# A change to a kernel

A Trainium2 kernel in raw Bass for eight cores. Each change is traced through the code before it is run; then its result is given, and at the end why.

## The inputs

From the reference program:

~~~python
D_MODEL = 1024
BATCH = 16
SEQ = 2048
DEPTH = 2
EPS = 1e-6
POOL_WINDOWS = (2, 4, 8, 16)
POOL_GROUPS = 4
POOL_DH = D_MODEL // 8
POOL_WIDTH = POOL_GROUPS * POOL_DH
CONV_WIDTH = D_MODEL // 2
CONV_K = 3
AB_IN = POOL_WIDTH + 3 * CONV_WIDTH
AB_OUT = POOL_WIDTH + CONV_WIDTH
SGU_CHUNK = 128
SGU_GROUPS = 4
SGU_DH = D_MODEL // 8
SGU_WIDTH = SGU_GROUPS * SGU_DH
SB_HEADS = 8
SB_DH = 64
SB_WIDTH = SB_HEADS * SB_DH
SB_BLOCK = 128
CD_IN = 2 * SGU_WIDTH + 3 * SB_WIDTH
CD_OUT = SGU_WIDTH + SB_WIDTH
D_FF = 4 * D_MODEL
N_AB = (DEPTH + 1) // 2
N_CD = DEPTH // 2
kernel_name = 'hybrid_pool_conv_sgu_stickbreak_trunk'
def setup_inputs(seed: int = 0) -> dict:
    key = jax.random.key(seed)
    ks = jax.random.split(key, 20)
    nrm = jax.random.normal
    f32 = jnp.float32
    res_scale = 1.0 / math.sqrt(2 * DEPTH)
    return {
        'x': nrm(ks[0], (BATCH, SEQ, D_MODEL), f32),
        'mix_norm_g': 1.0 + 0.01 * nrm(ks[1], (DEPTH, D_MODEL), f32),
        'mlp_norm_g': 1.0 + 0.01 * nrm(ks[2], (DEPTH, D_MODEL), f32),
        'ab_w_in': nrm(ks[3], (N_AB, D_MODEL, AB_IN), f32) * D_MODEL ** -0.5,
        'pool_w': nrm(ks[4], (N_AB, POOL_GROUPS, POOL_DH, POOL_DH), f32) * POOL_DH ** -0.5,
        'pool_scale': 1.0 + 0.02 * nrm(ks[5], (N_AB, POOL_GROUPS, POOL_DH), f32),
        'conv_w': nrm(ks[6], (N_AB, CONV_K, CONV_WIDTH), f32) * CONV_K ** -0.5,
        'conv_b': 0.01 * nrm(ks[7], (N_AB, CONV_WIDTH), f32),
        'ab_w_out': nrm(ks[8], (N_AB, AB_OUT, D_MODEL), f32) * AB_OUT ** -0.5 * res_scale,
        'cd_w_in': nrm(ks[9], (N_CD, D_MODEL, CD_IN), f32) * D_MODEL ** -0.5,
        'sgu_norm_g': 1.0 + 0.01 * nrm(ks[10], (N_CD, SGU_WIDTH), f32),
        'sgu_norm_b': 0.01 * nrm(ks[11], (N_CD, SGU_WIDTH), f32),
        'sgu_w': nrm(ks[12], (N_CD, SGU_GROUPS, SGU_CHUNK, SGU_CHUNK), f32) * SGU_CHUNK ** -0.5,
        'sgu_b': 1.0 + 0.01 * nrm(ks[13], (N_CD, SGU_GROUPS, SGU_CHUNK), f32),
        'cd_w_out': nrm(ks[14], (N_CD, CD_OUT, D_MODEL), f32) * CD_OUT ** -0.5 * res_scale,
        'mlp_w1': nrm(ks[15], (DEPTH, D_MODEL, D_FF), f32) * D_MODEL ** -0.5,
        'mlp_w2': nrm(ks[16], (DEPTH, D_FF, D_MODEL), f32) * D_FF ** -0.5 * res_scale,
        'final_norm_g': 1.0 + 0.01 * nrm(ks[17], (D_MODEL,), f32),
    }
~~~

## The kernel

This version passes the check below. Parts that the changes do not touch are left out, as marked.

~~~python
import contextlib
import numpy as np
import concourse.bass as bass
import concourse.mybir as mybir
from concourse.bass_utils import run_bass_kernel_spmd
F32 = mybir.dt.float32
BF16 = mybir.dt.bfloat16
AF = mybir.ActivationFunctionType
ALU = mybir.AluOpType
AXX = mybir.AxisListType.X
NCORES = 8
SEQ = 2048
# ... lines 13 to 23 left out
MM = 0.2158
# ... lines 25 to 36 stand in the diff
        self.n = 0
# ... lines 38 to 53 left out
    def wait_ge(self, sig, *key):
        v = sig.at(*key)
        if v > self.met.get(sig.name, 0):
            self.met[sig.name] = v
            self.e.wait_ge(sig.sem, v)
def in_time(lines):
    due = []
# ... lines 61 to 78 left out
def _prep_weights(inp):
# ... lines 80 to 86 left out
    def mlp_blocks(l):
        w1 = inp["mlp_w1"][l]
# ... lines 89 to 113 left out
def _prep_new(inp):
    def col(v, n):
        return v.reshape(n, 128).T
    cf = np.zeros((128, 144), np.float32)
# ... lines 118 to 134 left out
    cb = np.concatenate([inp["pool_w"][0].transpose(1, 0, 2).reshape(128, 512), floor.reshape(128, 512)],
                        axis=1).astype(np.float32)
    return dict(ncf=cf, bsb=bsb, ncb=cb)
class Stage:
    def __init__(self, kind, s, p, l=0, part=0):
        self.kind, self.s, self.p, self.l, self.part = kind, s, p, l, part
        self.key = (kind, s, p, l, part)
        self.first = s == 0 and p == 0
        self.steps = []
        self.bank = {}
        self.at = {}
        self.t0 = self.t1 = 0.0
        self.pos = 0
        self.off = {}
        self.seven = False
    def end(self, *tag):
        return self.at[tag][1]
    def last(self):
        return self.steps[-1][0]
# ... lines 154 to 173 stand in the diff
         ("out", 0, 1, 0), ("l1", 1, 0, 0), ("att", 1, 0, 0),
# ... lines 175 to 181 stand in the diff
        for p in range(4):
            for kind, s, l, part in ORDER:
                if kind != "att" or p >= 2:
                    self.stages.append(Stage(kind, s, p, l, part))
# ... lines 186 to 191 stand in the diff
            if st.kind == "att":
                st.t0 = t + 30.0
                st.t1 = t = st.t0 + ATT_STEP * 4 * sum(self.chunks(st.p, i) for i in range(8)) + 30.0
# ... lines 195 to 204 left out
    def get(self, kind, s, p, l=0, part=0):
        return self.by[kind, s, p, l, part]
    def chunks(self, p, i):
        return ((p - 2) * 8 + i) // 2 + 1
    def fill(self, st):
# ... lines 210 to 221 stand in the diff
            st.seven = later and SEVEN["up"]
            if st.seven:
                steps += [(x, 4) for x in seven_order(8, True)]
# ... lines 225 to 232 left out
        elif st.kind == "l1":
            st.seven = later and SEVEN["qk"]
            steps += [(("v", n), 8) for n in range(8)]
            if st.seven:
                steps += [(x, 4) for x in seven_order(4, True)]
            else:
# ... lines 239 to 260 stand in the diff
        if st.kind == "up":
            if st.seven:
                return [(x, 1, None) for x, n in st.steps]
# ... lines 264 to 283 left out
        st.slots = col
# ... lines 285 to 294 left out
class Kernel:
# ... lines 296 to 300 left out
        self.plan = Plan()
# ... lines 302 to 310 left out
        for st in self.plan.stages:
# ... lines 312 to 323 left out
        self.free = {}
# ... lines 325 to 338 left out
    def memory(self):
        new = self.sb
        self.off = 16512
# ... lines 342 to 345 left out
        self.mx = [new("mix%d" % i, [128, 2, 8, 512], BF16) for i in range(2)]
# ... lines 347 to 350 left out
        self.cf = new("cfs", [128, 144], F32)
        self.R = new("R", [128, 4, 128], F32)
        self.cb = new("cbs", [128, 1024], BF16)
        self.wmt = new("wmt", [128, 512], BF16)
        self.ones = new("ones", [128, 128], BF16)
# ... lines 356 to 374 left out
        self.PA = new("PA", [128, 1040], F32, o + 4096)
# ... lines 376 to 383 stand in the diff
        self.keep, self.C, self.A, self.sq, self.stg, self.none, self.carry = [], [], [], [], [], [], []
# ... lines 385 to 394 left out
        h0, h1, x0, x1, m0 = at["h0"], at["h1"], at["xn0"], at["xn1"], at["mix0"]
# ... lines 396 to 406 left out
        st, nc = self.stack, self.nc
# ... lines 408 to 411 left out
        self.ae, self.an = sig("ae"), sig("an")
        self.de, self.dt, self.dw, self.dn, self.da = sig("de"), sig("dt"), sig("dw"), sig("dn"), sig("da")
# ... lines 414 to 427 left out
    def bank(self, i):
        return self.psum[i // 2][:, (i % 2) * 512:(i % 2) * 512 + 512]
# ... lines 430 to 438 left out
    def landed(self, e, pos, n=1):
# ... lines 440 to 455 left out
    def norms(self, units):
# ... lines 457 to 473 stand in the diff
            o = get("out", 0, p, 1)
            out.append((1, p, "in1", o.t0, o.t1 - o.t0))
# ... lines 476 to 479 left out
            out.append((0, p, "fin", d.t0 + 2.0, 60.0))
            d = get("down", 1, p, 1, 1)
# ... lines 482 to 488 stand in the diff
    def piecewise(self, s, p, which):
# ... lines 490 to 496 stand in the diff
    def unit_time(self, s, p, u):
        l, o = (0, 1) if s == 0 else (1, 0)
        a, b = self.plan.get("up", o, p, l, 0), self.plan.get("down" if s == 0 else "up", o, p, l, 1)
        t0, t1 = a.t0 + AT_FROM, b.t0 + (b.t1 - b.t0) * AT_UPTO[s]
        return t0 + (t1 - t0) * u / 32
    def steps_all(self, s, p):
        t = self.plan.get("att", s, p).t0
        n = 0
        for u in range(32):
            a, i = u // 8, u % 8
            for k in range(self.plan.chunks(p, i)):
                yield n, u, a, i, k, (p - 2) * 8 + i - 1 - 2 * k, t
# ... lines 509 to 519 stand in the diff
            if what == "xb":
                e.wait_ge(self.de, "gc", q, p, j, 1)
            elif what == "a":
                e.wait_ge(self.de, "pb", q, p, g)
                if p % 2 == 0:
                    e.wait_ge(self.pw, "pah", q, p, g)
            elif what == "x":
                e.wait_ge(self.de, "pb", q, p, g)
            elif what == "pr":
                e.wait_ge(self.ae, "y", q, p, j)
                e.wait_ge(self.de, "cv", q, p, j)
# ... lines 531 to 541 stand in the diff
            self.over(e, "down", s, p, l, 0)
        elif (s, l) == (0, 0):
            if j < 8:
                self.conv_room(e, 1, p, 4, "xb")
# ... lines 546 to 552 stand in the diff
        else:
# ... lines 554 to 602 left out
    def xn_room(self, e, s, p, which):
        if which == "in":
            if p > 0:
                for t in range(2):
# ... lines 607 to 613 stand in the diff
                    self.stores_over(e, 0)
# ... lines 615 to 625 left out
    def sent(self, e, s, p, t, c):
        e.wait_ge(self.tl[c] if self.tail(s, p, "fin") else self.ol[s][t * 4 + c % 4], s, p, t, c)
    def tok_room(self, e, st):
        s, p, l = st.s, st.p, st.l
# ... lines 630 to 636 stand in the diff
                e.wait_ge(self.hs[i], 1 - s, p)
# ... lines 638 to 647 left out
    def sums_over(self, e, st):
        if later_stage(self.plan, st).seven:
            for i in range(3):
                e.wait_ge(self.cst[i], "end", st.key)
# ... lines 652 to 673 left out
        elif which in ("m0", "m1"):
# ... lines 675 to 678 left out
        st = self.plan.get("l1", s, p)
# ... lines 680 to 683 left out
    def mixed(self, e, st, t):
        s, p = st.s, st.p
        if st.l == 0:
            e.wait_ge(self.ae, "pl", s, p, 0, t)
            e.wait_ge(self.de, "gb", s, p, 3, t)
        else:
            e.wait_ge(self.da, "gt", s, p, t, 3)
            if p < 2:
                e.wait_ge(self.da, "av", s, p, 3, t)
            else:
                e.wait_ge(self.da, "ava", s, p, 3, t)
# ... lines 695 to 707 left out
    def bank_free(self, pe, b):
        for sig, key in self.free.get(b, ()):
            pe.wait_ge(sig, *key)
    def pe_main(self, pe, units):
        for st in self.plan.stages:
# ... lines 713 to 718 left out
            elif st.kind == "up":
                yield from (self.pe_up7(pe, st) if st.seven else self.pe_up(pe, st))
            elif st.kind == "down":
# ... lines 722 to 733 stand in the diff
            self.done_with(pos, 2, st.at[tag][1], self.mm, st.key, tag)
    def pe_l0(self, pe, st):
        s, p = st.s, st.p
        x = self.xn[s]
        for tag, m in st.steps:
            what, i, t = tag
# ... lines 740 to 746 stand in the diff
                    pe.wait_ge(self.dn, "ap", s, p, "in", t, k)
# ... lines 748 to 754 left out
            self.free[b] = [(self.ae if what in ("xb", "a") else self.de, (what, s, p, i, t))]
    def pe_out(self, pe, st):
        x = self.operand(st)
# ... lines 758 to 765 stand in the diff
        for tag, m in st.steps:
# ... lines 767 to 776 left out
        for g, prod in seven_order(groups, True):
# ... lines 778 to 816 left out
        up = self.plan.get("up", st.s, st.p, st.l, st.part)
# ... lines 818 to 835 left out
        up = self.plan.get("up", st.s, st.p, st.l, st.part)
        ops = self.sums(st)
        for g, prod in seven_order(4, False):
# ... lines 839 to 873 left out
    def pe_l1(self, pe, st):
        s, p = st.s, st.p
        x = self.xn[s]
        for tag, m in st.steps:
            what = tag[0]
# ... lines 879 to 903 left out
    def pe_norm(self, pe, s, p, which, start, length):
# ... lines 905 to 920 stand in the diff
        for t in range(2):
            yield start + (t + 0.45) * L
            pe.wait_ge(self.dn, "sum", s, p, which, t)
            self.bank_free(pe, SIDE)
            i = pe.e.matmul(self.bank(SIDE), lhsT=self.ones[:], rhs=x[:, t, 0, :], start=True, stop=True)
            i.then_inc(*self.sm.up("ss", s, p, which, t))
# ... lines 927 to 933 stand in the diff
            for c in range(8):
                if st.seven:
                    tag = (c // 2, {(0, 0): 2, (0, 1): 4, (1, 0): 3, (1, 1): 7}[t, c % 2])
# ... lines 937 to 954 stand in the diff
                yield self.gate_time(s, p, t, g)
                pe.wait_ge(self.de, "sv", s, p, 4 * t + 3)
# ... lines 957 to 964 left out
    def pe_scores(self, pe, s, p):
        mx = self.mx[0]
        for u in range(32):
# ... lines 968 to 977 left out
            m0 = max(p * 8, gi - 1) - p * 8
# ... lines 979 to 1017 left out
        mx = self.mx[0]
        b = self.bank(SIDE)
        for n, u, a, i, k, lo, due in self.steps_all(s, p):
# ... lines 1021 to 1067 left out
        st = self.plan.get("l1", 0, 0)
# ... lines 1069 to 1073 left out
        self.free[SIDE] = [(self.dn, ("R",))]
# ... lines 1075 to 1080 left out
        self.free[SIDE] = [(self.dn, ("vmax",))]
# ... lines 1082 to 1103 left out
        for st in self.plan.stages:
# ... lines 1105 to 1114 left out
    def act_l0(self, act, st):
        s, p = st.s, st.p
        for tag, m in st.steps:
            what, i, t = tag
# ... lines 1119 to 1122 left out
            self.conv_room(act, s, p, i, what)
            c = t * 512
            out = self.XB[:, c:c + 512] if what == "xb" else self.PA[:, 16 + c:528 + c]
# ... lines 1126 to 1137 stand in the diff
        for g in (3, 2, 1, 0):
            for t in range(2):
# ... lines 1140 to 1146 stand in the diff
        act.wait_ge(self.ae, "relu", st.key, j, t)
        act.e.activation(out=self.hid[j // 8][:, t, j % 8, :], in_=self.bank(b),
                         func=AF.Square).then_inc(*self.ae.up("up", st.key, j, t))
# ... lines 1150 to 1201 left out
    def act_l1(self, act, st):
        s, p = st.s, st.p
        for tag, m in st.steps:
            what = tag[0]
# ... lines 1206 to 1226 left out
            else:
# ... lines 1228 to 1237 left out
                elif prod == 5:
# ... lines 1239 to 1242 left out
                    self.copy(act, self.cq[g % 2][:], b).then_inc(*self.ae.up("f5", st.key, g))
                else:
# ... lines 1245 to 1247 left out
                    self.copy(act, self.qk_out(g, j, t), b).then_inc(*self.ae.up("qk", s, p, g, j, t))
    def act_norm(self, act, s, p, which, start, length):
        h, x = self.h[s], self.xn[s]
        L = length / 2
# ... lines 1252 to 1258 stand in the diff
                act.e.activation(out=x[:, t, c, :], in_=h[:, t, c, :],
                                 func=AF.Square).then_inc(*self.an.up("sq", s, p, which, t, c))
                if last:
# ... lines 1262 to 1268 stand in the diff
        for t in range(2):
            for q in range(2):
                yield start + (t + 0.14 * q) * L
# ... lines 1272 to 1276 left out
                                 func=AF.Square).then_inc(*self.an.up("sq", s, p, which, t, q))
# ... lines 1278 to 1286 stand in the diff
        m = self.ms[t]
        act.wait_ge(self.cl[4], "cf")
# ... lines 1289 to 1292 left out
        act.e.activation(out=m[:], in_=self.bank(b), func=AF.Ln, scale=1.0 / D,
                         bias=self.cf[:, 60:61]).then_inc(*self.an.up("ln", s, p, which, t))
        act.wait_ge(self.an, "ln", s, p, which, t)
        act.e.activation(out=m[:], in_=m[:], func=AF.Exp, scale=-0.5).then_inc(*self.an.up("rs", s, p, which, t))
    def act_keep(self, act, s, p):
        z2 = self.psum[ZBANKS[0] // 2][:].rearrange("p (b n) -> p b n", b=2)
        for u in range(32):
# ... lines 1300 to 1307 left out
            act.e.activation(out=k2[:, :, c0:256], in_=z2[:, :, c0:256], func=AF.Sigmoid,
                             scale=-0.125).then_inc(*self.an.up("keep", s, p, u))
# ... lines 1310 to 1321 left out
    def act_attend(self, act, s, p):
        z2 = self.psum[ZBANKS[0] // 2][:].rearrange("p (b n) -> p b n", b=2)
        for n, u, a, i, k, lo, due in self.steps_all(s, p):
# ... lines 1325 to 1332 left out
            act.e.activation(out=k2[:, :, c0:256], in_=z2[:, :, c0:256], func=AF.Sigmoid,
                             scale=-0.125).then_inc(*self.an.up("keepa", s, p, n))
    def act_bound(self, act):
        st = self.plan.get("l1", 0, 0)
# ... lines 1337 to 1348 left out
        for st in self.plan.stages:
# ... lines 1350 to 1371 left out
        for st in self.plan.stages:
# ... lines 1373 to 1384 left out
    def dve_l0(self, dve, st):
        s, p = st.s, st.p
        mx = self.mx[s]
        for tag, m in st.steps:
            what, i, t = tag
# ... lines 1390 to 1394 left out
            if what == "gc":
                dve.wait_ge(self.ae, "xb", s, p, i, t)
                self.conv_room(dve, s, p, i, "pr")
                out, other = self.PR[:, 2 + c:514 + c], self.XB[:, c:c + 512]
# ... lines 1399 to 1418 stand in the diff
            yield self.pool_time(s, p, g) - 3.0
# ... lines 1420 to 1425 left out
            if p % 2 == 0:
                pooled.then_inc(*self.de.up("pb1", s, p, g))
                dve.e.tensor_tensor(out=tmp[:, 16:32], in0=src[:, 16:32], in1=self.cf[:, 80 + g * 16:96 + g * 16],
                                    op=ALU.mult).then_inc(*self.de.up("pb2", s, p, g))
                dve.wait_ge(self.de, "pb2", s, p, g)
                dve.e.tensor_tensor(out=self.pb[:, 0:16], in0=tmp[:, 16:32], in1=self.PA[:, 16:32],
                                    op=ALU.subtract).then_inc(*self.de.up("pb", s, p, g))
            else:
                pooled.then_inc(*self.de.up("pb", s, p, g))
# ... lines 1435 to 1437 left out
    def dve_add(self, dve, st):
# ... lines 1439 to 1445 stand in the diff
    def dve_add7(self, dve, st):
# ... lines 1447 to 1500 left out
        st = self.plan.get("l1", s, p)
# ... lines 1502 to 1521 left out
                dve.e.tensor_scalar(out=self.vnb[:, m, :], in0=self.bank(st.bank["sv", m]), scalar1=self.st6[:, m, 6:7],
                                    scalar2=self.st6[:, m, 7:8], op0=ALU.subtract,
                                    op1=ALU.mult).then_inc(*self.de.up("sv", s, p, m))
# ... lines 1525 to 1529 left out
    def dve_gates(self, dve, s, p):
        mx = self.mx[0]
        for t in range(2):
            for g in range(4):
                yield self.gate_time(s, p, t, g) + 0.5
                dve.wait_ge(self.sm, "gt", s, p, t, g)
                dve.wait_ge(self.ae, "u", s, p, g, t)
# ... lines 1537 to 1539 left out
                dve.e.scalar_tensor_tensor(out=b3, in0=b3, scalar=self.cf[:, 61 + g:62 + g],
                                           in1=self.R[:, g:g + 1, :].broadcast_to([128, 4, 128]), op0=ALU.mult,
                                           op1=ALU.add).then_inc(*self.da.up("gb", s, p, t, g))
                dve.wait_ge(self.da, "gb", s, p, t, g)
                dve.e.tensor_tensor(out=mx[:, t, g, :], in0=ba, in1=mx[:, t, g, :],
                                    op=ALU.mult).then_inc(*self.da.up("gt", s, p, t, g))
    def dve_norm(self, dve, s, p, which, start, length):
        h, x = self.h[s], self.xn[s]
        col = {"in": 0, "m0": 8, "in1": 16, "m1": 24, "fin": 32}[which]
# ... lines 1549 to 1556 stand in the diff
            if not fine:
                yield t0 + 0.28 * L
# ... lines 1559 to 1584 left out
    def dve_inputs(self, dve, st):
        s, p = st.s, st.p
        x, T = self.xn[s], self.TT
        which, n, t3 = ("in1", 2, self.hid[0][:, 0, 0:4, :]) if st.kind == "l1" else ("m%d" % st.l, st.l, x[:, 1, 0:4, :])
        start, length = next(y[3:] for y in self.norms((p,)) if y[:3] == (s, p, which))
        t0 = start + length
# ... lines 1591 to 1594 left out
        dve.e.tensor_tensor(out=T[:, 0], in0=lo1, in1=lo0, op=ALU.subtract).then_inc(*self.dt.up("t1", s, p, n))
# ... lines 1596 to 1606 left out
        get = self.plan.get
# ... lines 1608 to 1630 left out
        up = self.plan.get("up", st.s, st.p, st.l, st.part)
        lo, hi = self.hid
        a, b, d = self.tok[st.l, st.s, st.part]
        after = self.plan.get("out", 1, st.p, 1).t0 + 2.0 if (st.l, st.s, st.part) == (1, 0, 1) else 0.0
# ... lines 1635 to 1716 left out
        keep, C, A = self.keep[s][0], self.C[s][0], self.A[s][0]
# ... lines 1718 to 1722 left out
        for n, u, a, i, k, lo, due in self.steps_all(s, p):
# ... lines 1724 to 1812 left out
    def weight_sums(self, e, st):
        sig = self.pg if self.on_pool(st) else self.dw
        pairs = [(2 * g, 2 * g + 1) for g in range({"up": 8, "down": 4, "l1": 4}[st.kind])]
        for g, (c1, c2) in enumerate(pairs):
            if st.kind == "down":
                n, when = 2, st.end(c2, 0)
                A11, A12, A21, A22 = (st.pos + st.off[c, k] for c in (c1, c2) for k in range(2))
                tok = self.tok[st.l, 0, st.part]
            else:
                n = 1
                x, y = (("q", g), ("k", g)) if st.kind == "l1" else (c1, c2)
                when = st.end(*(("k", g, 0) if st.kind == "l1" else (c2, 0)))
# ... lines 1825 to 1846 left out
    def stage_room(self, e, st):
# ... lines 1848 to 1859 left out
        else:
# ... lines 1861 to 1867 stand in the diff
                    e.wait_ge(self.hs[i], 1, 0)
# ... lines 1869 to 1884 left out
    def pool_ring(self, pool, units):
        plan = self.plan
        n = 0
        for i, (pos, width, st, name, src) in enumerate(plan.pieces):
# ... lines 1889 to 1911 left out
                data = self.wblk[src]
# ... lines 1913 to 1919 stand in the diff
                pool.e.memset(self.PR[:, 0:2], 0.0).then_inc(*self.pw.up("pr", s, p, i))
            else:
                pool.wait_ge(self.pw, "prh", s, p - 1, i)
                pool.e.tensor_copy(out=self.PR[:, 0:2], in_=self.prh[s][:, i, :]).then_inc(*self.pw.up("pr", s, p, i))
            if p % 2 == 0:
                yield st.end("gc", i, 1) + 1.3
                pool.wait_ge(self.de, "gc", s, p, i, 1)
                pool.e.tensor_copy(out=self.prh[s][:, i, :], in_=self.PR[:, 1024:1026]).then_inc(*self.pw.up("prh", s, p, i))
# ... lines 1928 to 1934 stand in the diff
            if p % 2 == 0:
# ... lines 1936 to 1940 left out
            pool.wait_ge(self.ae, "a", s, p, i, 0)
            pool.wait_ge(self.ae, "a", s, p, i, 1)
# ... lines 1943 to 1957 left out
        st = self.plan.get("l1", s, p)
# ... lines 1959 to 1992 left out
        for st in self.plan.stages:
# ... lines 1994 to 2005 left out
    def sp_setup(self, sp):
        yield -100.0
        sp.e.dma_start(out=self.cf[:], in_=self.ncf_d).then_inc(*self.cl[4].up("cf"))
# ... lines 2009 to 2011 left out
    def sp_x(self, sp, s, p):
        get = self.plan.get
        if p == 0:
            start = -90.0 if s == 0 else 3.0
# ... lines 2016 to 2026 stand in the diff
                    sp.wait_ge(self.dn, "ap", 0, 0, "in", 1, 7)
                if p > 0:
                    sp.wait_ge(self.dn, "ap", s, p - 1, "fin", t, c + n - 1)
# ... lines 2030 to 2035 left out
# ... lines 2036 to 2044 stand in the diff
# ... lines 2045 to 2048 left out
    def send(self, e, s, p, t, c):
        e.wait_ge(self.dn, "ap", s, p, "fin", t, c)
# ... lines 2051 to 2057 left out
        get = self.plan.get
# ... lines 2059 to 2087 left out
        t0 = m.t1 + 1.0
# ... lines 2089 to 2133 left out
        for n, u, a, i, k, lo, due in self.steps_all(s, p):
# ... lines 2135 to 2167 left out
        if st.kind in ("out", "up"):
# ... lines 2169 to 2176 left out
        groups = {"up": 8, "down": 4, "l1": 4}[st.kind]
# ... lines 2178 to 2259 left out
~~~

## The check

Each version is built for the chip and then run in the instruction-level simulator with its race detector on. The run must end, and the outputs must be finite and agree with the reference within bounds. A version can fail by a data race, a semaphore race, a deadlock, NaN or inf, wrong values, a read of memory that it has not written, or a refusal by the build. The simulator fills memory that was never written with NaN and refuses most reads of bytes that still belong to an earlier tile.

## Change 1, to the kernel above

~~~diff
--- before.py
+++ after.py
@@ -25,12 +25,14 @@
 ZBANKS = (4, 5)
 SIDE = 6
 SEVEN = {"up": False, "down": True, "qk": True}
-PARTS = ((0,), (1, 2, 3))
+L0_STEPS = (("a", 0), ("xb", 0), ("gc", 0), ("a", 1), ("xb", 1), ("gc", 1), ("gb", 0), ("a", 2), ("xb", 2), ("gc", 2),
+            ("gb", 1), ("a", 3), ("xb", 3), ("gc", 3), ("gb", 2), ("gb", 3))
 POOL_LAG, POOL_STEP = 7.0, 2.2
 GATE_LAG, GATE_STEP = 3.0, 2.4
 AT_FROM, AT_UPTO = 24.0, (0.5, 0.6)
 PV_LAG = 13.0
 ATT_STEP = 12.0
+OUT_LAG = 4.0
 class Sig:
     def __init__(self, name, sem, step, table, final):
         self.name, self.sem, self.step, self.table, self.final = name, sem, step, table, final
@@ -154,20 +156,18 @@
 def seven_order(groups, ahead):
     out = [(0, 1)] if ahead else []
     for g in range(groups):
-        if ahead:
-            out += [(g, 5), (g, 6)]
-        else:
-            out += [(g, 1), (g, 5)]
+        last = g + 1 == groups
+        out += [(g, 5), (g, 6)] if ahead else [(g, 1), (g, 5)]
         if g:
             out.append((g - 1, 4))
-        out += [(g, 2), (g, 3)] if ahead else [(g, 6), (g, 2), (g, 3)]
-        if ahead and g + 1 < groups:
-            out.append((g + 1, 1))
-        out.append((g, 7))
+        if ahead:
+            out += [(g, 7), (g, 2), (g, 3)] if last else [(g, 2), (g, 3), (g + 1, 1), (g, 7)]
+        else:
+            out += [(g, 6), (g, 2), (g, 7), (g, 3)]
     return out + [(groups - 1, 4)]
 def weight_set(st):
     return (st.kind, st.l, st.part)
-ORDER = (("l0", 0, 0, 0), ("l0", 0, 0, 1), ("l0", 1, 0, 0), ("out", 0, 0, 0), ("l0", 1, 0, 1),
+ORDER = (("l0", 0, 0, 0), ("out", 0, 0, 0), ("l0", 1, 0, 0),
          ("up", 0, 0, 0), ("down", 0, 0, 0), ("up", 0, 0, 1), ("down", 0, 0, 1),
          ("out", 1, 0, 0), ("l1", 0, 0, 0), ("att", 0, 0, 0),
          ("up", 1, 0, 0), ("down", 1, 0, 0), ("up", 1, 0, 1), ("down", 1, 0, 1),
@@ -175,7 +175,7 @@
          ("up", 0, 1, 0), ("down", 0, 1, 0), ("up", 0, 1, 1), ("out", 1, 1, 0), ("down", 0, 1, 1),
          ("up", 1, 1, 0), ("down", 1, 1, 0), ("up", 1, 1, 1), ("down", 1, 1, 1))
 MAIN = (0, 1, 2, 3, 7)
-WIDE = (0, 1, 2, 3, 7, 4, 5)
+POOL_BANKS = (SIDE, 4)
 class Plan:
     def __init__(self):
         self.stages = []
@@ -186,6 +186,7 @@
         self.by = {st.key: st for st in self.stages}
         self.pieces = []
         self.piece_at = {}
+        self.banks = [0, 1, 2, 3, 7, 4, 5]
         pos = 0
         t = 0.0
         for st in self.stages:
@@ -210,12 +211,7 @@
         steps = st.steps
         later = not st.first
         if st.kind == "l0":
-            if st.s == 1 and st.part == 0:
-                steps += [((what, 0, t), 8) for t in range(2) for what in ("xb", "gc", "a")] + [(("gb", 0, t), 8) for t in range(2)]
-            else:
-                for i in PARTS[st.part]:
-                    for what in ("xb", "gc", "a", "gb"):
-                        steps += [((what, i, t), 8) for t in range(2)]
+            steps += [((what, i, t), 8) for what, i in L0_STEPS for t in range(2)]
         elif st.kind == "out":
             steps += [((c, t), 8) for c in range(8) for t in range(2)]
         elif st.kind == "up":
@@ -239,22 +235,28 @@
                 steps += [((what, a, t), 8) for a in range(4) for what in "qk" for t in range(2)]
             steps += [(("sv", n), 8) for n in range(8)]
             steps += [(("u", g, t), 8) for g in range(4) for t in range(2)]
-        banks = WIDE if st.kind in ("l0", "l1") else MAIN
-        n = 0
+        wide = st.kind != "up" and st.kind != "down"
+        old = [b for b in self.banks if wide or b in MAIN]
+        if st.kind == "l0":
+            old.remove(POOL_BANKS[1])
+        A, B, C = (old[0], old[3]), (old[1], old[4]), old[2]
+        if st.kind == "down":
+            A, B = (old[0], old[0]), (old[1], old[3])
         for tag, m in steps:
-            if st.seven and len(tag) == 2 and tag[0] not in ("v", "sv"):
+            if st.seven and tag[0] not in ("v", "sv", "u"):
                 g, prod = tag
-                if st.kind == "down":
-                    st.bank[tag] = {1: 0, 2: 0, 5: 1, 3: 1}.get(prod, 2 + g % 2)
-                else:
-                    st.bank[tag] = {1: g % 2, 2: g % 2, 5: 2, 3: 2}.get(prod, (3, 7)[g % 2])
-                    n = 5
-            else:
-                st.bank[tag] = banks[n % len(banks)]
-                n += 1
+                b = A[g % 2] if prod in (1, 2) else C if prod in (5, 3) else B[g % 2]
+            else:
+                b = old[0]
+            st.bank[tag] = b
+            for order in (old, self.banks):
+                order.remove(b)
+                order.append(b)
+            if tag == ("v", 7):
+                A, B, C = (old[0], old[3]), (old[1], old[4]), old[2]
     def blocks(self, st):
         if st.kind == "l0":
-            return [((what, i), 2, 4 * i + k) for i in PARTS[st.part] for k, what in enumerate(("xb", "gc", "a", "gb"))]
+            return [((what, i), 2, 4 * i + ("xb", "gc", "a", "gb").index(what)) for what, i in L0_STEPS]
         if st.kind == "out":
             return [(c, 2, (B_OUT1 if st.l else B_OUT0) + c) for c in range(8)]
         base = B_MLP1 if st.l else B_MLP0
@@ -376,8 +378,8 @@
         self.X1 = new("X1", [128, 1040], F32, o + 8256)
         self.X2 = new("X2", [128, 1040], F32, o + 12416)
         self.PR = new("PR", [128, 1032], F32, o + 16576)
-        self.Y = new("Y", [128, 1024], F32, o + 20704)
-        self.pb = new("pb", [128, 1024], BF16, o + 24800)
+        self.Y = [new("Y%d" % i, [128, 1024], F32, o + 20704 + 4096 * i) for i in range(2)]
+        self.pb = new("pb", [128, 1024], BF16, o + 28896)
         self.vnb = new("vnb", [128, 8, 512], BF16, at["hid1"])
         self.sgst = new("sgst", [128, 1024], F32, at["TT"])
         self.vsq = new("vsq", [128, 8, 512], BF16, at["TT"])
@@ -457,17 +459,17 @@
         out = []
         for p in units:
             get = self.plan.get
-            l0, l0b, l1 = get("l0", 0, p), get("l0", 1, p, 0, 1), [get("l1", s, p) for s in range(2)]
+            l0, l0b, l1 = get("l0", 0, p), get("l0", 1, p), [get("l1", s, p) for s in range(2)]
             if p == 0:
-                out += [(0, 0, "in", -26.0, 26.0), (1, 0, "in", l0.t0 + 16.0, 40.0)]
+                out += [(0, 0, "in", -26.0, 26.0), (1, 0, "in", l0.t0 + 18.0, 56.0)]
             else:
                 if p != 2:
                     d = get("up", 1, p - 1, 1, 0)
                     out.append((0, p, "in", d.t0 + 84.0, 60.0))
                 else:
                     out.append((0, p, "in", l0.t0 - 40.0, 36.0))
-                out.append((1, p, "in", l0.t0 + 26.0, 34.0))
-            out.append((0, p, "m0", l0b.t0, l0b.t1 - l0b.t0))
+                out.append((1, p, "in", l0.t0 + 36.0, 44.0))
+            out.append((0, p, "m0", l0b.t0 + 1.0, 50.0))
             o = get("out", 1, p)
             out.append((0, p, "in1", o.t0, o.t1 - o.t0))
             out.append((1, p, "m0", l1[0].t0 + 2.0, 46.0))
@@ -482,7 +484,7 @@
             if self.tail(1, p, "fin"):
                 out.append((1, p, "fin", d.t1 - 4.0, 16.0))
             elif p + 1 in units:
-                out.append((1, p, "fin", d.t1, 26.0))
+                out.append((1, p, "fin", d.t1, 32.0))
         return out
     def tail(self, s, p, which):
         return which == "fin" and s == 1 and p % 2 == 1
@@ -490,7 +492,7 @@
         return self.tail(s, p, which) or (s, p, which) == (0, 0, "in")
     def pool_time(self, s, p, g):
         i = 3 - g
-        st = self.plan.get("l0", s, p, 0, min(i, 1))
+        st = self.plan.get("l0", s, p)
         return st.end("a", i, 1) + POOL_LAG + POOL_STEP * g
     def gate_time(self, s, p, t, g):
         return self.plan.get("l1", s, p).t1 + GATE_LAG + (t * 4 + g) * GATE_STEP
@@ -509,11 +511,13 @@
                 n += 1
                 t += ATT_STEP
     def setup_time(self):
-        return self.plan.get("l0", 1, 0, 0, 1).t0 + 10.0
+        return self.plan.get("l0", 1, 0).t0 + 10.0
     def over(self, e, kind, s, p, l=0, part=0):
         st = self.plan.get(kind, s, p, l, part)
         e.wait_ge(self.mm, st.key, st.last())
     def conv_room(self, e, s, p, i, what):
+        if s == 0 and p > 0 and i < 2:
+            self.over(e, "down", 1, p - 1, 1, 1)
         if i > 0 or s == 1:
             q, j = (s, i - 1) if i > 0 else (0, 3)
             g = 3 - j
@@ -531,11 +535,11 @@
                 if p % 2 == 0:
                     e.wait_ge(self.pw, "prh", q, p, j)
             elif what == "y":
-                e.wait_ge(self.de, "gb", q, p, j, 1)
+                q, j = (s, i - 2) if i > 1 else (0, i + 2)
+                if i > 1 or s == 1:
+                    e.wait_ge(self.de, "gb", q, p, j, 1)
             else:
                 e.wait_ge(self.sm, "pl", q, p, g, 1)
-        elif p > 0:
-            self.over(e, "down", 1, p - 1, 1, 1)
     def hid_room(self, e, st, j):
         s, p, l = st.s, st.p, st.l
         if st.part == 1:
@@ -546,7 +550,7 @@
                 self.conv_room(e, 1, p, 4, "a")
             else:
                 self.conv_room(e, 1, p, 4, "pr")
-                self.conv_room(e, 1, p, 4, "y")
+                e.wait_ge(self.de, "gb", 1, p, 3, 1)
                 self.conv_room(e, 1, p, 4, "pb")
         elif (s, l) == (1, 1):
             self.over(e, "down", 0, p, 1, 1)
@@ -607,7 +611,7 @@
                     for c in range(4, 8):
                         self.sent(e, s, p - 1, t, c)
         elif which == "m0":
-            self.over(e, "l0", s, p, 0, 1)
+            self.over(e, "l0", s, p)
             if s == 1:
                 self.over(e, "down", 0, p, 0, 1)
                 if p == 0:
@@ -630,7 +634,7 @@
         if st.part == 1:
             self.over(e, "down", s, p, l, 0)
         if (l, s) == (0, 0):
-            self.over(e, "l0", 1, p, 0, 1)
+            self.over(e, "l0", 1, p)
             self.over(e, "out", 0, p, 0)
         elif (l, s, st.part) in ((0, 1, 0), (0, 1, 1), (1, 0, 0)):
             for i in range(3):
@@ -722,12 +726,14 @@
                 yield from (self.pe_down7(pe, st) if st.seven else self.pe_down(pe, st))
             elif st.kind == "l1":
                 yield from self.pe_l1(pe, st)
-    def rows8(self, pe, st, tag, pos, x, t):
+    def rows8(self, pe, st, tag, pos, x, t, last=None):
         self.landed(pe, pos, 2)
         b = st.bank[tag]
         self.bank_free(pe, b)
         out = self.bank(b)
         for k in range(8):
+            if k == 7 and last:
+                pe.wait_ge(*last)
             i = pe.e.matmul(out, lhsT=self.weight(pos, k), rhs=x[:, t, k, :], start=(k == 0), stop=(k == 7))
         i.then_inc(*self.mm.up(st.key, tag))
         if t == 1:
@@ -740,7 +746,7 @@
             yield st.at[tag][0]
             b = st.bank[tag]
             pos = st.pos + st.off[what, i]
-            if st.first and i == 0 and what == "xb":
+            if st.first and tag[:2] == L0_STEPS[0]:
                 self.landed(pe, pos, 2)
                 out = self.bank(b)
                 for k in range(8):
@@ -758,8 +764,13 @@
         for tag, m in st.steps:
             c, t = tag
             yield st.at[tag][0]
-            self.mixed(pe, st, t)
-            self.rows8(pe, st, tag, st.pos + st.off[c], x, t)
+            if c == 0 and st.l == 0:
+                pe.wait_ge(self.ae, "pl", st.s, st.p, 0, t)
+                pe.wait_ge(self.de, "gb", st.s, st.p, 2, t)
+                self.rows8(pe, st, tag, st.pos + st.off[c], x, t, (self.de, "gb", st.s, st.p, 3, t))
+            else:
+                self.mixed(pe, st, t)
+                self.rows8(pe, st, tag, st.pos + st.off[c], x, t)
             self.free[st.bank[tag]] = [(self.de, ("add", st.key, tag))]
     def pe_up(self, pe, st):
         x = self.xn[st.s]
@@ -905,16 +916,16 @@
         x = self.xn[s]
         L = length / 2
         if self.piecewise(s, p, which):
-            for t, c, due in self.chunk_times(s, p, which, start, L):
+            for t, c, due, n in self.chunk_times(s, p, which, start, L):
                 yield due + 1.6
                 pe.wait_ge(self.an, "sq", s, p, which, t, c)
                 b = (SIDE, 4)[t]
-                if c == 0:
+                if n == 0:
                     pe.wait_ge(self.dn, "ones")
                     self.bank_free(pe, b)
-                i = pe.e.matmul(self.bank(b), lhsT=self.ones[:], rhs=x[:, t, c, :], start=(c == 0), stop=(c == 7),
+                i = pe.e.matmul(self.bank(b), lhsT=self.ones[:], rhs=x[:, t, c, :], start=(n == 0), stop=(n == 7),
                                 skip_group_check=True)
-                if c == 7:
+                if n == 7:
                     i.then_inc(*self.sm.up("ss", s, p, which, t))
                     self.free[b] = [(self.an, ("ln", s, p, which, t))]
             return
@@ -927,7 +938,7 @@
             self.free[SIDE] = [(self.an, ("ln", s, p, which, t))]
     def chunk_times(self, s, p, which, start, L):
         if which == "in":
-            return [(t, c, start + t * L + c * 0.7) for t in range(2) for c in range(8)]
+            return [(t, c, start + t * L + c * 0.7, c) for t in range(2) for c in range(8)]
         st = self.plan.get("down", s, p, 1, 1)
         out = []
         for t in range(2):
@@ -937,18 +948,20 @@
                 else:
                     tag = (c, t)
                 out.append((st.end(*tag) + 1.0, t, c))
-        return [(t, c, due) for due, t, c in sorted(out)]
+        out.sort()
+        return [(t, c, due, [x[2] for x in out if x[1] == t].index(c)) for due, t, c in out]
     def pe_pool(self, pe, s, p):
         for g in (3, 2, 1, 0):
             for t in range(2):
                 yield self.pool_time(s, p, g) + 0.3 * t
                 pe.wait_ge(self.cl[1], "pool")
                 pe.wait_ge(self.de, "pb", s, p, g)
-                self.bank_free(pe, SIDE)
-                i = pe.e.matmul(self.bank(SIDE), lhsT=self.cb[:, g * 128:(g + 1) * 128],
+                b = POOL_BANKS[t]
+                self.bank_free(pe, b)
+                i = pe.e.matmul(self.bank(b), lhsT=self.cb[:, g * 128:(g + 1) * 128],
                                 rhs=self.pb[:, t * 512:(t + 1) * 512], start=True, stop=True)
                 i.then_inc(*self.sm.up("pl", s, p, g, t))
-                self.free[SIDE] = [(self.ae, ("pl", s, p, g, t))]
+                self.free[b] = [(self.ae, ("pl", s, p, g, t))]
     def pe_gates(self, pe, s, p):
         for t in range(2):
             for g in range(4):
@@ -1126,12 +1139,12 @@
             self.copy(act, out, st.bank[tag]).then_inc(*self.ae.up(what, s, p, i, t))
     def act_conv(self, act, s, p):
         for i in range(4):
-            st = self.plan.get("l0", s, p, 0, min(i, 1))
+            st = self.plan.get("l0", s, p)
             yield st.end("gc", i, 1) + 1.2
             act.wait_ge(self.cl[4], "cf")
             act.wait_ge(self.de, "gc", s, p, i, 1)
             self.conv_room(act, s, p, i, "y")
-            act.e.activation(out=self.Y[:], in_=self.PR[:, 2:1026], func=AF.Identity, scale=self.cf[:, 52 + i:53 + i],
+            act.e.activation(out=self.Y[i % 2][:], in_=self.PR[:, 2:1026], func=AF.Identity, scale=self.cf[:, 52 + i:53 + i],
                              bias=self.cf[:, 56 + i:57 + i]).then_inc(*self.ae.up("y", s, p, i))
     def act_pool(self, act, s, p):
         mx = self.mx[s]
@@ -1140,7 +1153,7 @@
                 yield self.pool_time(s, p, g) + 0.3 * t + 0.4
                 act.wait_ge(self.sm, "pl", s, p, g, t)
                 (self.mix0_room if s == 0 else self.mix1_room)(act, s, p, 0)
-                act.e.activation(out=mx[:, t, g, :], in_=self.bank(SIDE), func=AF.Copy,
+                act.e.activation(out=mx[:, t, g, :], in_=self.bank(POOL_BANKS[t]), func=AF.Copy,
                                  scale=self.cf[:, 40 + g:41 + g]).then_inc(*self.ae.up("pl", s, p, g, t))
     def square_relu(self, act, st, b, j, t):
         act.e.activation(out=self.bank(b), in_=self.bank(b), func=AF.Relu).then_inc(*self.ae.up("relu", st.key, j, t))
@@ -1252,7 +1265,7 @@
         if self.piecewise(s, p, which):
             last = which == "fin"
             order = self.chunk_times(s, p, which, start, L)
-            for t, c, due in order:
+            for t, c, due, n in order:
                 yield due
                 self.h_final(act, s, p, which, t, c)
                 self.xn_room(act, s, p, which)
@@ -1262,7 +1275,7 @@
                     act.wait_ge(self.an, "sq", s, p, which, t, c)
                     act.e.activation(out=h[:, t, c, :], in_=h[:, t, c, :], func=AF.Copy,
                                      scale=self.cf[:, 32 + c:33 + c]).then_inc(*self.an.up("scaled", s, p, t, c))
-                if c == 7:
+                if n == 7:
                     yield due + 2.2
                     self.act_rstd(act, s, p, which, t, (SIDE, 4)[t])
             return
@@ -1278,9 +1291,9 @@
             yield start + (t + 0.5) * L
             self.act_rstd(act, s, p, which, t, SIDE)
     def act_out(self, act, s, p, which, start, length):
-        for t, last, due in self.chunk_times(s, p, which, start, length / 2):
+        for t, _, due, n in self.chunk_times(s, p, which, start, length / 2):
             for c in range(1, 8, 2):
-                if last == 7:
+                if n == 7:
                     yield due + 4.5 + 0.1 * c
                     self.send(act, s, p, t, c)
     def act_rstd(self, act, s, p, which, t, b):
@@ -1399,20 +1412,21 @@
             else:
                 dve.wait_ge(self.de, "cv", s, p, i)
                 (self.mix0_room if s == 0 else self.mix1_room)(dve, s, p, 0)
-                out, other = mx[:, t, 4 + i, :], self.Y[:, c:c + 512]
+                out, other = mx[:, t, 4 + i, :], self.Y[i % 2][:, c:c + 512]
             dve.e.tensor_tensor(out=out, in0=self.bank(st.bank[tag]), in1=other,
                                 op=ALU.mult).then_inc(*self.de.up(what, s, p, i, t))
     def dve_conv(self, dve, s, p):
         for i in range(4):
-            st = self.plan.get("l0", s, p, 0, min(i, 1))
+            st = self.plan.get("l0", s, p)
             yield st.end("gc", i, 1) + 2.4
             dve.wait_ge(self.ae, "y", s, p, i)
             dve.wait_ge(self.pw, "pr", s, p, i)
             w0, w1 = self.cf[:, 44 + i:45 + i], self.cf[:, 48 + i:49 + i]
-            dve.e.scalar_tensor_tensor(out=self.Y[:], in0=self.PR[:, 1:1025], scalar=w1, in1=self.Y[:], op0=ALU.mult,
+            Y = self.Y[i % 2]
+            dve.e.scalar_tensor_tensor(out=Y[:], in0=self.PR[:, 1:1025], scalar=w1, in1=Y[:], op0=ALU.mult,
                                        op1=ALU.add).then_inc(*self.de.up("cv1", s, p, i))
             dve.wait_ge(self.de, "cv1", s, p, i)
-            dve.e.scalar_tensor_tensor(out=self.Y[:], in0=self.PR[:, 0:1024], scalar=w0, in1=self.Y[:], op0=ALU.mult,
+            dve.e.scalar_tensor_tensor(out=Y[:], in0=self.PR[:, 0:1024], scalar=w0, in1=Y[:], op0=ALU.mult,
                                        op1=ALU.add).then_inc(*self.de.up("cv", s, p, i))
     def dve_pool(self, dve, s, p):
         for g in (3, 2, 1, 0):
@@ -1439,7 +1453,7 @@
         h = self.h[st.s]
         for tag, m in st.steps:
             c, t = tag
-            yield st.end(*tag) + 0.2
+            yield st.end(*tag) + (OUT_LAG if st.kind == "out" else 0.2)
             dve.wait_ge(self.mm, st.key, tag)
             self.back(dve, st, t, c)
             self.plus(dve, h[:, t, c, :], st.bank[tag], h[:, t, c, :]).then_inc(*self.de.up("add", st.key, tag))
@@ -1549,8 +1563,7 @@
         L = length / 2
         fine = self.piecewise(s, p, which)
         if fine:
-            seen = [c for c in self.chunk_times(s, p, which, start, L) if c[1] == 7]
-            when = [(t, due + 4.0) for t, c, due in seen]
+            when = [(t, due + 4.0) for t, c, due, n in self.chunk_times(s, p, which, start, L) if n == 7]
         else:
             when = [(0, start), (1, start + L)]
         for t, t0 in when:
@@ -1861,7 +1874,7 @@
             if st.part == 1:
                 self.sums_over(e, self.plan.get("down", 0, 0, st.l, 0))
             if st.l == 0:
-                self.over(e, "l0", 1, 0, 0, 1)
+                self.over(e, "l0", 1, 0)
                 self.over(e, "out", 0, 0, 0)
             elif st.part == 0:
                 for i in range(3):
@@ -1913,7 +1926,7 @@
             pool.e.dma_start(out=self.slots(pos, width), in_=data).then_inc(*self.rg[pos % RING].up(i))
     def pool_conv(self, pool, s, p):
         for i in range(4):
-            st = self.plan.get("l0", s, p, 0, min(i, 1))
+            st = self.plan.get("l0", s, p)
             yield st.at["xb", i, 0][0]
             self.conv_room(pool, s, p, i, "pr")
             if p % 2 == 0:
@@ -1928,7 +1941,7 @@
     def pool_windows(self, pool, s, p):
         for g in (3, 2, 1, 0):
             i = 3 - g
-            st = self.plan.get("l0", s, p, 0, min(i, 1))
+            st = self.plan.get("l0", s, p)
             PA = self.PA
             yield st.at["a", i, 0][0]
             self.conv_room(pool, s, p, i, "a")
@@ -2016,11 +2029,11 @@
         elif p == 2:
             start = get("l0", 0, 2).t0 - (80.0 if s == 0 else 10.0)
         else:
-            start = get("up", 1, p - 1, 1, 0).t0 + 32.0 if s == 0 else get("l0", 0, p).t0 + 10.0
+            start = get("up", 1, p - 1, 1, 0).t0 + 32.0 if s == 0 else get("l0", 0, p).t0 + 16.0
         n = 1 + s
         for t in range(2):
             for c in range(0, 8, n):
-                yield start + t * (30.0 if s == 0 else 12.0) * (p > 0) + c * 0.5
+                yield start + t * (30.0 if s == 0 else 16.0) * (p > 0) + c * 0.5
                 if (s, p, t) == (0, 0, 1):
                     sp.wait_ge(self.xl[0][0][XGATE], 0)
                 if (s, p) == (1, 0):
@@ -2036,9 +2049,9 @@
     def sp_out(self, sp, s, p, which, start, length):
         L = length / 2
         if self.tail(s, p, which):
-            for t, last, due in self.chunk_times(s, p, which, start, L):
+            for t, _, due, n in self.chunk_times(s, p, which, start, L):
                 for c in range(0, 8, 2):
-                    if last == 7:
+                    if n == 7:
                         yield due + 4.5 + 0.1 * c
                         self.send(sp, s, p, t, c)
             return
~~~

### Trace

1. Hunks in order.
   - Constants: `PARTS` becomes `L0_STEPS`; `OUT_LAG` is new.
   - `seven_order`: product 7 moves ahead of 3 (`down`) and ahead of 2 and 3 in the last group (`l1`).
   - `ORDER`: one `l0` per stream, with `out 0` between them.
   - `WIDE` becomes `POOL_BANKS = (6, 4)` plus a least-recently-used list, `self.banks`.
   - `fill` and `blocks`: new step order; banks taken from that list.
   - `Y` doubles, `pb` moves.
   - Norm windows, `pool_time` and `setup_time` are retimed.
   - `conv_room`, `hid_room`, `xn_room`, `tok_room` and `stage_room` get new waits or keys.
   - `rows8` gains `last`; `pe_l0` tests a new first tag; `pe_out` splits its wait.
   - `chunk_times` returns a rank `n`; its users follow.
   - The pool matmul and copy use two banks; `act_conv` and `dve_conv` use `Y[i % 2]`.
   - `dve_add` is lagged; the `sp_x` times move.

2. Step list. `L0_STEPS` has 16 pairs: a, xb, gc and gb for i = 0..3. `blocks` gives index `4*i + (xb,gc,a,gb)`, the old numbering. Blocks and steps share one order, so the weight ring is released in order.

3. Banks. `self.banks` always holds seven entries, since each chosen `b` is removed and appended.
   - In `l0`, `old` lacks 4, so six banks rotate. Step 6 (`a,1,0`) reuses the bank of step 0 (`a,0,0`); step 12 (`gb,0,0`) reuses that of step 6. Each reuse passes `bank_free` in `rows8`.
   - In `down`, A = old[0], B = (old[1], old[3]), C = old[2]: distinct, the old pairing.
   - In `l1`, A, B and C are recomputed after `("v", 7)` from a permutation of seven: five distinct banks. `u` and `sv` take `old[0]`; the `tag[0] not in (...)` test keeps the three-part `u` tags from being unpacked.

4. Does `out` now meet another user of 4 and 5? It is wide for the first time.
   - Pool matmuls leave `self.free[4] = [(self.ae, ("pl",...))]`, and `rows8` waits on it. Afterwards `out` sets `free` to the `add`.
   - For p < 2, scores on `ZBANKS` run inside up and down windows. For s=1 they end at 0.6 of `up(0,p,1,1)`, ahead of `out(1,p,1)`. Their `free` entries are in left-out lines. The later `l1` and `l0` stages already took banks 4 and 5 through the same dictionary.

5. Pool on bank 4. PE writes `POOL_BANKS[t]` and ACT reads `POOL_BANKS[t]`. The piecewise norms accumulate t=1 in bank 4. (0,0,"in") runs before the first pool matmul and leaves the `ln` key in `free`. The tail "fin" runs in a `down`, limited to MAIN, and finishes a few microseconds past it; the first pool matmul comes about 17 us into `l0`. No accumulation is cut by the pool.

6. Memory. Y0 is o+20704..24800, Y1 o+24800..28896, pb o+28896..30944. Two hid buffers of 16384 bytes end at 32768, if contiguous as X2 ending at 16576 implies. No overlap.

7. Y lifetimes.
   - s=0: i=0 and 1 wait for no `gb`. For p>0, `i < 2` makes both wait for `down(1,p-1,1,1)`, the last reader of hid. For p=0 no `down` has run.
   - i=2 waits `gb` 0; i=3 waits `gb` 1.
   - s=1: i=0 gives (0,2), on Y0; i=1 gives (0,3), on Y1. Both match.
   - `hid_room` would have received only `gb` 2 from `conv_room(1,p,4,"y")`; the explicit `self.de, "gb", 1, p, 3, 1` closes that.
   - The other branches keep j = i-1, and s=0, i=0, p>0 still gets the `down` wait.

8. Can `l0` lock up? Each step takes 8 × 0.2158 = 1.73 us. Ends of the t=1 steps: a0 3.5, xb0 6.9, gc0 10.4, a1 13.8, xb1 17.3, gc1 20.7, gb0 24.2, a2 27.6, gc2 34.5, a3 41.4, gc3 48.3, gb3 55.2.
   - ACT issues y0 at 11.6, before the a1 copy (about 12.1), which waits for `pb` g=3 from DVE. DVE issues that at about 14, behind gc0 and cv0 (12.8), which need y0 and `pr` 0. No loop.
   - Pool enters the i=1 windows at 10.4 and waits for `pb` 3, perhaps holding back `prh` 0 (11.7). The first user of `prh` 0 on another engine is gc1, at 19 on DVE, behind `pb` 3. No loop.
   - Middle trip: `pb` 2 is issued at 22.2 and needs sm `pl` 3, a PE matmul at 17. y2 at 35.7 needs gb0, done near 24.
   - Last trip: y3 at 49.5 needs gb1 (38); cv3 at 50.7; gb3 follows.
   - With the norm on SIDE in s=1: m0 PE at 12.3 and 37.3; pool g=1 at 36.8 and 37.1. `free[SIDE]` waits for the ACT copy, whose matmul was already issued.

9. First operand. `tag[:2] == L0_STEPS[0]` matches `("a", 0, t)` for both t, so each half's first step waits chunk by chunk on `ap`. For later stages the `ap` wait is in left-out lines and cannot be read; a wait tied to "xb" would now be late, since a0 comes first.

10. `pe_out`, c = 0, l = 0. The wait on `pl` 0,t covers all pools (order 3,2,1,0). `gb` 2,t covers slots 4..6, as DVE is strict FIFO. At k = 7, `last` waits `gb` 3,t before slot 7 is read. For c ≥ 1 `mixed` waits for everything.

11. Lagged adds. The last add is due at out.t1+4. The m0 square for s=0 is issued at l0b.t0+1 and waits for adds. Before those adds DVE holds nothing of the new stage that needs a later ACT item, since gc starts near 8.6. Seven banks give about 12 us before reuse. The retimed (0,p,"m0") still waits `over(l0, s, p)` before writing `xn`.

12. Product order. Outputs map as 2→(c even,t0), 4→(odd,t0), 3→(even,t1), 7→(odd,t1).
   - In `down`, 7 now precedes 3, so for t=1 chunk 1 ends before chunk 0, and chunk 6 is last. A start at c==0 would have come second; rank `n` repairs it: n==0 starts, n==7 stops. All five printed users unpack four fields, with the same sorted list.
   - Does 7 need 2 or 3? Banks pair 1/2, 5/3 and 6/7/4; 7 shares its bank only with 6 and 4 and stays between them. PE iterates `seven_order` and `act_l1` iterates `st.steps`. The DVE bodies are left out.

13. SP. The next x load for s=1 moves to l0.t0+16 and +32, while "fin" lengthens to 32 (L = 16). At a load's time the matching half is further along than before (10 and 22 against L = 13). The squares at +36 and +58 come after loads issued at 16..20 and 32..35.

14. Weighing. No printed line leaves an access unordered or a cycle of waits. The riskiest new access is the second Y buffer inside hid, closed by the `i < 2` wait, the (s, i-2) rule and the explicit `gb` 3 wait in `hid_room`. What remains open is unseen: score banks against `out`, the `ap` wait for non-first stages, and the DVE handling of products. A race would be the likeliest failure there. The forecast is a pass.

Verdict before the run: it passes the check (chance of passing: 72 in 100).

### Result

The version passed the check. It also gave the right result on a Trainium2 chip.

## Why change 1 passed

A near version deadlocked:

~~~text
DeadlockException: Deadlock detected!
simulate(): machine quiescent with 5 timeline(s) still parked — deadlock:
  Core 0: DVE waits for SP, SP waits for DVE.
  The program has branches, so an instruction said to be still to come may never run.
  Core 0: DVE is stuck at I-43704 (EventSemaphore, just before kernel.py:1596): ol14 (Sem175) is 0 and must be >= 16. SP I-60638 (DMACopy, kernel.py:2069) would add 16, but comes 4 instructions after I-60634, where SP is stuck; 3 more instructions would add to it.
[cut]
~~~

From that version to this one (the hunks that bear on the fault; 8 others are left out):

~~~diff
--- before.py
+++ after.py
@@ -2030,9 +2030,9 @@
             start = get("l0", 0, 2).t0 - (80.0 if s == 0 else 10.0)
         else:
-            start = get("up", 1, p - 1, 1, 0).t0 + 32.0 if s == 0 else get("l0", 0, p).t0 + 10.0
+            start = get("up", 1, p - 1, 1, 0).t0 + 32.0 if s == 0 else get("l0", 0, p).t0 + 16.0
         n = 1 + s
         for t in range(2):
             for c in range(0, 8, n):
-                yield start + t * (30.0 if s == 0 else 12.0) * (p > 0) + c * 0.5
+                yield start + t * (30.0 if s == 0 else 16.0) * (p > 0) + c * 0.5
                 if (s, p, t) == (0, 0, 1):
                     sp.wait_ge(self.xl[0][0][XGATE], 0)
~~~

The likeliest place to break is the in-order SP queue around stream 1's "fin" norm. In `sp_x` each load waits on `self.dn, "ap", s, p - 1, "fin", t, c + n - 1`, while `send` stores that norm's results and DVE waits for earlier stores.

The near version's window line is not printed; since the hunks said to bear on the fault leave the window alone, it presumably already had the 32 us window, so that L = 16 and the second half starts 16 after the stage. Yet it kept `start` at `+ 10.0` with a `12.0` offset, putting second-half loads at 22, 23, 24 and 25. A load parked there holds every store behind it.

The message fits: DVE waits for `ol14`, which SP I-60638 would raise, and SP is stuck at I-60634. Likely this is stream 1, t = 1, c = 0 after p = 0: `ol[s][t * 4 + c % 4]`, if named by stream and index, and a count still 0. The message says that SP waits for DVE; which signal it waits for is cut.

The new lines put loads at 16..19 and 32..35, the second group at or after the window's end, so the stores should be queued first. That queue order follows the due times is inferred from the `yield` lines; the merging code and the due times of this norm's stores are in left-out lines.

The rank `n` hunks close a different risk, in the tail norm, whose stores signal `self.tl` rather than `ol`. That fault alone was not run.

The trace in hindsight. Partly reached. Step 13 looked at the right loads and at L = 16, but compared them only with the norm's progress and the squares, never with the `send` entries sharing SP's queue. Step 14's "No printed line leaves" a cycle therefore rested on an unchecked pair, and its riskiest access, the second Y buffer, was not where the near version broke.

Step 13 is false in one number: "16..20". With n = 2, c is 0, 2, 4, 6, so the last is due at 19.

Step 12's rank reasoning holds. Steps 4, 9 and 12 leaned on left-out lines; the pass settles those doubts for this version on the executed paths.

To carry over. When a norm window is lengthened or a load retimed, list the loads and stores sharing one in-order issuing queue by due time, and check that no load waiting on a result precedes a store which that result's producer needs.
